# A change to a kernel

A Trainium2 kernel in raw Bass. Each change is traced through the code before it is run; then its result is given, and at the end why.

## The inputs

From the reference program:

~~~python
D_MODEL = 1024
BATCH = 1
SEQ = 128
DEPTH = 1
DEC_BATCH = 1
DEC_SEQ = 128
PAST_LEN = 128
GRID_W = 64
N_HEADS_ATT = 8
N_KV_HEADS = 2
GQA_GROUP = N_HEADS_ATT // N_KV_HEADS
DH_ATT = 64
D_ATT = N_HEADS_ATT * DH_ATT
ROPE_THETA = 10000.0
Q_BLOCK = 128
N_HEADS_M = 4
DH_M = 128
D_M = N_HEADS_M * DH_M
CHUNK = 128
D_MIX = D_ATT + D_M
N_GATE_COLS = 4 * N_HEADS_M
P_IN = D_ATT + 2 * N_KV_HEADS * DH_ATT + 4 * D_M + N_GATE_COLS
N_EXPERTS = 64
TOP_K = 8
N_GROUPS = 8
TOPK_GROUPS = 4
D_EXPERT = 256
ROUTED_SCALE = 2.5
TOKEN_BLOCK = 128
EPS = 1e-6
NEG_INIT = -1e30
kernel_name = "hybrid_mlstm_gqa_moe_diffusion_step"
_drawn_inputs = setup_inputs
def setup_inputs(seed: int = 0) -> dict:
    key = jax.random.key(seed)
    ks = jax.random.split(key, 32)
    nrm = lambda i, shape, s=1.0: jax.random.normal(ks[i], shape, jnp.float32) * s
    d = D_MODEL
    return {
        "x_prompt": nrm(0, (BATCH, SEQ, d)),
        "x_sample": nrm(1, (DEC_BATCH, DEC_SEQ, d)),
        "cache_attn_k": nrm(2, (DEC_BATCH, DEPTH, N_KV_HEADS, PAST_LEN, DH_ATT)),
        "cache_attn_v": nrm(3, (DEC_BATCH, DEPTH, N_KV_HEADS, PAST_LEN, DH_ATT)),
        "state_mlstm_c": nrm(4, (DEC_BATCH, DEPTH, 2, N_HEADS_M, DH_M, DH_M), 0.1),
        "state_mlstm_n": nrm(5, (DEC_BATCH, DEPTH, 2, N_HEADS_M, DH_M), 0.1),
        "state_mlstm_m": nrm(6, (DEC_BATCH, DEPTH, 2, N_HEADS_M), 0.5),
        "c": nrm(7, (DEC_BATCH, d)),
        "c_ctx": nrm(8, (d,)),
        "w_mod": nrm(9, (DEPTH, d, 6 * d), 0.3 * d ** -0.5),
        "b_mod": nrm(10, (DEPTH, 6 * d), 0.02),
        "norm1_w": 1.0 + nrm(11, (DEPTH, d), 0.05),
        "norm2_w": 1.0 + nrm(12, (DEPTH, d), 0.05),
        "w_in": nrm(13, (DEPTH, d, P_IN), d ** -0.5),
        "q_norm_w": 1.0 + nrm(14, (DEPTH, DH_ATT), 0.05),
        "k_norm_w": 1.0 + nrm(15, (DEPTH, DH_ATT), 0.05),
        "b_gates": nrm(16, (DEPTH, 2, 2, N_HEADS_M), 0.1) + jnp.array([0.0, 3.0], jnp.float32)[None, :, None, None],
        "m_norm_w": 1.0 + nrm(17, (DEPTH, D_M), 0.05),
        "w_out": nrm(18, (DEPTH, D_MIX, d), D_MIX ** -0.5),
        "router_w": nrm(19, (DEPTH, d, N_EXPERTS), d ** -0.5),
        "router_bias": nrm(20, (DEPTH, N_EXPERTS), 0.01),
        "w_gate": nrm(21, (DEPTH, N_EXPERTS, d, D_EXPERT), d ** -0.5),
        "w_up": nrm(22, (DEPTH, N_EXPERTS, d, D_EXPERT), d ** -0.5),
        "w_down": nrm(23, (DEPTH, N_EXPERTS, D_EXPERT, d), D_EXPERT ** -0.5),
        "ws_gate": nrm(24, (DEPTH, d, D_EXPERT), d ** -0.5),
        "ws_up": nrm(25, (DEPTH, d, D_EXPERT), d ** -0.5),
        "ws_down": nrm(26, (DEPTH, D_EXPERT, d), D_EXPERT ** -0.5),
    }
def setup_inputs(seed=0):
    import zlib
    import numpy as np
    out = dict(_drawn_inputs(seed))
    spreads = {}
    factors = {'cache_attn_k': 4.052,
     'cache_attn_v': 4.055,
     'state_mlstm_c': 5.06,
     'state_mlstm_n': 8.0,
     'state_mlstm_m': 7.33,
     'q_norm_w': 8.0,
     'm_norm_w': 8.0,
     'router_bias': 2.764}
    for name, (base, spread) in spreads.items():
        noise = np.random.default_rng([zlib.crc32(name.encode()), seed]).standard_normal(out[name].shape)
        drawn = base * np.exp(spread * noise) if base else spread * noise
        out[name] = __import__('jax').numpy.asarray(drawn.astype(out[name].dtype))
    for name, factor in factors.items():
        out[name] = (out[name] * factor).astype(out[name].dtype)
    return out
~~~

## The kernel

This version passes the check below. Parts that the changes do not touch are left out, as marked.

~~~python
from contextlib import ExitStack
import numpy as np
import concourse.bass as bass
from concourse import mybir
F32 = mybir.dt.float32
F32R = mybir.dt.float32r
I32 = mybir.dt.int32
ALU = mybir.AluOpType
ACT = mybir.ActivationFunctionType
AX = mybir.AxisListType
P = 128
NST = 2
D = 1024
# ... lines 14 to 17 left out
NE, TOPK, NG, TOPG = 64, 8, 8, 4
GE = NE // NG
FE = 256
JF = FE // P
# ... lines 22 to 33 left out
CAP = 64
SMALL = 32
N_FIXED, N_BIG = 8, 40
PAIR, QUAD = 2, 4
# ... lines 38 to 40 left out
NSLOT = 4
NTILE = 3 * NSLOT
# ... lines 43 to 48 left out
TURNS = 2
STEPS, GROUPS = 6 + 10 * TURNS, 3 + 5 * TURNS
CH = 4096
UNITS = NE // NSLOT
QUAD_UNITS = {12 // 2 * it + 2 + j for it in range(TURNS) for j in range(2)} | {UNITS - 2, UNITS - 1}
# ... lines 54 to 68 left out
PLACE, REPLACES, NTH = place_tiles()
def build(nc, t, o, overflow_at=CAP):
    ctx = ExitStack()
    with ctx:
        early = ExitStack()
        late = ExitStack()
        def sb(name, shape, dt=F32, where=ctx):
            return where.enter_context(nc.sbuf_tensor(name, shape, dt))
        def sem(name):
            return ctx.enter_context(nc.semaphore(name))
        def bc(ap, axis, shape):
            return ap.unsqueeze(axis).to_broadcast(shape)
        bank = [ctx.enter_context(nc.psum_tensor(f"bank{b}", [P, 512], F32)) for b in range(8)]
# ... lines 82 to 96 left out
        where, fills, drains, before = {}, {}, {}, {}
# ... lines 98 to 114 left out
        def evacuated(eng, name):
            eng.wait_ge(drained[where[name]], drains[name])
# ... lines 117 to 127 left out
        xt = sb("xt", [P, NST, D])
# ... lines 129 to 132 left out
        gb = sb("gb", [P, NST, D])
# ... lines 134 to 241 left out
        ptone = sb("ptone", [P, 2, NST * P], F32R, where=late)
        gslot = sb("gslot", [P, 2], where=late)
# ... lines 244 to 246 left out
        actT = sb("actT", [P, JF, 2 * CAP], where=late)
# ... lines 248 to 253 left out
        yhi = sb("yhi", [P, 2, 512], F32R, where=late)
        ylo = sb("ylo", [P, 2, 512], F32R, where=late)
# ... lines 256 to 260 left out
        outb = xn[:, :].rearrange("p (s d) -> p s d", s=NST)
# ... lines 262 to 289 left out
        kw_ready = sem("kw_ready")
# ... lines 291 to 297 stand in the diff
        sort_consts, place_ready, turns_filled, turns_copied = (
# ... lines 299 to 304 left out
        sg_filled, sg_copied = sem("sg_filled"), sem("sg_copied")
# ... lines 306 to 312 stand in the diff
        x_filled, x_copied = sem("xe_filled"), sem("xe_copied")
# ... lines 314 to 316 left out
        a_filled, a_copied = sem("a_filled"), sem("a_copied")
# ... lines 318 to 324 stand in the diff
            ins.then_inc(s, 1)
# ... lines 326 to 372 left out
        def rest_of_weights(eng, c):
            eng.wait_ge(w_upper, ORDER.index(c) + 1)
            eng.tensor_tensor(proj_rest(c), proj_weights(c), proj_upper(c).bitcast(F32),
                              ALU.subtract).then_inc(first_rest if c == 1 else w_rest, 1)
        WOUT_PARTS = [slice(0, 2), slice(2, 4), slice(4, 8)]
        def rest_of_wout(eng, part):
            eng.wait_ge(wout_upper, part + 1)
            v = WOUT_PARTS[part]
            eng.tensor_tensor(wout_lo[:, v, :], wout[:, v, :], wout_hi[:, v, :].bitcast(F32),
                              ALU.subtract).then_inc(wout_rest, 1)
# ... lines 383 to 394 left out
        down_dram = t["w_down"][0].rearrange("e (p j) n -> e p (j n)", j=JF)
        def tile_of(kind, par, part, j):
            return 4 * part + j if kind == QUAD else 6 * par + 2 * part + j
# ... lines 398 to 403 stand in the diff
        def weights_ready(pe, kind, par, part, j, unit, again):
            i = tile_of(kind, par, part, j)
            if again:
                pe.wait_ge(tile_loaded[i], unit * 16 + (PLACE.count(i) * 16 + 16))
            else:
                g = unit_of(kind, par, unit) * NTILE + i
                pe.wait_ge(tile_loaded[PLACE[g]], NTH[g] * 16)
        block = ctx.enter_context(nc.Block())
        @block.sync
        def _(sp):
            def chunk_free(i):
                if isinstance(last_use[i], str):
                    product(sp, last_use[i])
                else:
                    sp.wait_ge(chunk_used, last_use[i])
            def load_chunk(i):
                if i >= 4:
                    chunk_free(i - 4)
                for src, off, w in loads[i]:
                    kk, n = src.shape[1], src.shape[2]
                    dst = chunk(i)[:, 0:kk * w].rearrange("p (k n) -> p k n", k=kk)[:, :, off:off + n]
                    sp.dma_start(dst, src).then_inc(chunk_loaded[i % 4], 16)
            def load_wout(half, after):
                product(sp, after)
                v = slice(4 * half, 4 * half + 4)
                sp.dma_start(wout[:, v, :], t["w_out"][0].rearrange("(k p) n -> p k n", p=P)[:, v, :]).then_inc(wout_loaded[half], 16)
            sp.dma_start(ccol[:, 0, :], t["c_ctx"].rearrange("(p k) -> p k", k=KD)).then_inc(c_loaded, 16)
            sp.dma_start(ccol[:, 1, :], t["c"][0].rearrange("(p k) -> p k", k=KD)).then_inc(c_loaded, 16)
            def load_tile(g, e):
                unit, i = divmod(g, NTILE)
                part = i // 4 if unit in QUAD_UNITS else i % 6 // 2
                sp.dma_start(tile(PLACE[g]), (gate_dram, up_dram, down_dram)[part][e]).then_inc(tile_loaded[PLACE[g]], 16)
            def load_first(g):
                unit, i = divmod(g, NTILE)
# ... lines 438 to 457 left out
            sp.wait_ge(wout_half_used, 1)
            for i in (5, 6, 9, 10):
                load_first(i)
            sp.wait_ge(hm_ready, 2)
            sp.wait_ge(state_out, 16 * 6)
            load_first(2)
            product(sp, "y1b")
# ... lines 465 to 495 stand in the diff
                    released(REPLACES[g])
                    load_tile(g, experts[i % 4 if unit in QUAD_UNITS else 2 * (i // 6) + i % 2])
            def experts_of(unit):
                return [expert_at(NSLOT * unit + j) for j in range(NSLOT)]
            refill(1, range(NSLOT, 2 * NSLOT), first=len(FILL) - NTILE)
            sp.wait_ge(order_ready, 1)
            for unit in range(2, UNITS - 1):
                refill(unit, experts_of(unit))
# ... lines 504 to 530 stand in the diff
            with sp.If(cnt > overflow_at):
                refill_round(1)
                for r in range(2, ROUNDS):
# ... lines 534 to 541 stand in the diff
                then_wait(pool, "pool", pool_done, ins)
# ... lines 543 to 590 left out
            def load_max_rows(s):
                pool.dma_start(dec[s].rearrange("p (d h) q -> p d (h q)", d=2),
                               bm_dram[:, s, :, :].rearrange("d h q -> d (h q)").partition_broadcast(P)).then_inc(bm_loaded[s], 16)
# ... lines 594 to 605 stand in the diff
            pool.dma_start(gb[:, :, :], g1_dram.partition_broadcast(P)).then_inc(g1_loaded, 16)
# ... lines 607 to 610 left out
            pool.tensor_tensor(g2, g2, brow[:, 1, :], ALU.add).then_inc(g2_biased, 1)
# ... lines 612 to 618 stand in the diff
                               pattern=[[1, P]], channel_multiplier=-1).then_inc(late_consts, 1)
# ... lines 620 to 628 left out
            for it in range(TURNS):
                pool.memset(below_cap[:, 24 * it + 8:24 * it + 16], float(SMALL - CAP)).then_inc(sort_consts, 1)
# ... lines 631 to 643 left out
            for s in range(NST):
# ... lines 645 to 653 stand in the diff
            with pool.If(cnt > overflow_at):
                add_residual(1)
        @block.tensor
        def _(pe):
            mm = nc.tensor.matmul
# ... lines 659 to 938 left out
            mm(ps[0:NE, 0:1], chosen[:, 0, :].bitcast(F32), ones[:, 0:1], start=True, stop=False)
            complete("counts", mm(ps[0:NE, 0:1], chosen[:, 1, :].bitcast(F32), ones[:, 0:1], start=False, stop=True))
# ... lines 941 to 952 stand in the diff
                                 ident[0:MR, r:r + 1].to_broadcast([MR, P]), rsb[:, row, :], start=True, stop=True)
                    ins.then_inc(g2_spread, 1)
            def shared_up():
                pe.wait_ge(ws_loaded, 32)
                shared_product(bank[7], EW).then_inc(su_filled, 1)
# ... lines 958 to 983 left out
            def gather(q, group):
                if q == 0:
                    pe.wait_ge(one_ready, group + 1)
                    pe.wait_ge(posm_ready, 1)
                if q == 3:
                    pe.wait_ge(x_copied, group * 4 + 1)
# ... lines 990 to 1002 left out
            def gate_up(kind, par, n, unit, group, again, spread=False):
                w = P // kind
                opening = not again and unit == 0
                if par == 0:
                    pe.wait_ge(x_copied, group * 4 + (3 if opening else 4))
                    pe.wait_ge(t_copied, n + 1)
                for part in range(2):
                    for j in range(kind):
                        weights_ready(pe, kind, par, part, j, unit, again)
                    for k in range(KD):
                        if opening and par == 0 and part == 0 and k == 6:
                            pe.wait_ge(x_copied, group * 4 + 4)
                        for j in range(kind):
                            weights = weights_of(kind, par, part, j, unit, again).rearrange("p (k f) -> p k f", k=KD)
                            slots = slice(par * P + j * w, par * P + (j + 1) * w)
                            ins = mm(bank[6][j * w:(j + 1) * w, part * FE:(part + 1) * FE], xe[:, k, slots],
                                     weights[:, k, :], start=(k == 0), stop=(k == KD - 1))
                    ins.then_inc((gate_used, e_filled)[part], 1)
# ... lines 1021 to 1052 stand in the diff
                        pe.wait_ge(t_copied, n + 2)
                    for f in range(JF):
                        for j in range(kind):
                            weights = weights_of(kind, par, 2, j, unit, again).rearrange("p (j n) -> p j n", j=JF)
                            ins = mm(bank[4 + h][j * w:(j + 1) * w, :], actT[:, f, j * w:(j + 1) * w],
                                     weights[:, f, 512 * h:512 * h + 512], start=(f == 0), stop=(f == JF - 1))
                    ins.then_inc(y_filled, 1)
            def activations_turned(n_pair):
                pe.wait_ge(e_act, n_pair + 1)
# ... lines 1062 to 1064 left out
            def turn_slots():
# ... lines 1066 to 1072 left out
                mm(bank[3][0:1, NE:2 * NE], count_col[:, :], place[:, :], start=True, stop=True).then_inc(order_filled, 1)
# ... lines 1074 to 1078 left out
            def two_steps(kind, e, n, group, unit, following, gates=gate_s, before=True, starts=False, shared=None, ends=False,
                          again=False):
# ... lines 1081 to 1087 stand in the diff
                slots_to_tokens(kind, 1, e + kind, gates)
                if starts:
                    sort_slots()
                down(kind, 0, n, unit, group, last, again)
                if shared == "gate":
                    shared_gate()
                elif shared == "rest":
                    shared_up()
                gate_up(kind, 1, n + 1, unit, group, again, spread=ends)
# ... lines 1097 to 1103 stand in the diff
                    pe.wait_ge(sact_ready, 1)
                if not last:
                    gather(0, group + 1)
                activations_turned(n + 1)
                if ends:
                    combine(0, n, halves=(1,))
                if not last:
                    for q in range(1, 4):
                        gather(q, group + 1)
                if shared == "rest":
                    shared_down()
# ... lines 1115 to 1121 stand in the diff
                gather(2, 0)
                pe.wait_ge(gate_ready, 1)
# ... lines 1124 to 1128 left out
                for it in range(TURNS):
                    two_steps(QUAD, 24 * it + 8, 10 * it + 4, 5 * it + 2, 6 * it + 2, PAIR, shared=("gate", "rest")[it])
                    for i in range(4):
# ... lines 1132 to 1138 stand in the diff
                    gather(q, groups)
                slots_to_tokens(PAIR, 0, 0, gate_s)
                two_steps(PAIR, 0, steps, groups, units, PAIR, before=False, again=True)
# ... lines 1142 to 1158 stand in the diff
            act.dma_start(bnr[0:6 * KD, :], t["b_mod"][0].rearrange("(r q) -> r q", q=P)).then_inc(col_loaded, 16)
            act.dma_start(bnr[6 * KD:7 * KD, :], t["norm1_w"][0].rearrange("(r q) -> r q", q=P)).then_inc(col_loaded, 16)
            act.dma_start(bnr[7 * KD:8 * KD, :], t["norm2_w"][0].rearrange("(r q) -> r q", q=P)).then_inc(col_loaded, 16)
            act.dma_start(xt[:, 0, :], t["x_prompt"][0]).then_inc(x_loaded, 16)
            act.dma_start(xt[:, 1, :], t["x_sample"][0]).then_inc(x_loaded, 16)
            act.wait_ge(c_loaded, 32)
            A(cexp[:, :, :], ccol[:, :, :], ACT.Exp, scale=-1.0).then_inc(c_exp, 1)
            def token_norm():
                for s in range(NST):
                    act.wait_ge(x_loaded, 32)
                    A(xn[:, s * D:s * D + D], xt[:, s, :], ACT.Square, accum_out=ss[:, 0, s:s + 1]).then_inc(sq_ready, 1)
                act.wait_ge(ms_ready, 1)
# ... lines 1171 to 1180 stand in the diff
                act.wait_ge(x2_first, s + 1)
                act.wait_ge(x2_squared, (2, 5)[s])
                A(rstd[:, 1, s:s + 1], half_ss[:, s, 1 + s:2 + s], ACT.Sqrt, bias=first_ms[:, s:s + 1],
                  scale=1.0 / D).then_inc(x2_root, 1)
            def layer_input(s):
# ... lines 1186 to 1191 left out
                act.sem_inc(drained[where[f"x2T{s + 2}"]], 1)
            def copy_out(name, dst, cols_=slice(0, 512), src_shape=None, rows_=P, **kw_):
# ... lines 1194 to 1197 left out
                drain(name, A(dst, src, ACT.Copy, **kw_))
            def rows_out(name):
                ps = product(act, f"r{name}")
                drain(f"r{name}", A(rsb[:, MODS.index(name), :], ps[0:MR, 0:MW], ACT.Copy))
            def upper_weights(c):
# ... lines 1203 to 1205 left out
                A(proj_upper(c), proj_weights(c), ACT.Copy).then_inc(w_upper, 1)
# ... lines 1207 to 1209 left out
            def token_upper(b):
# ... lines 1211 to 1218 left out
                act.sem_inc(drained[where[f"xT{b}"]], 1)
            token_upper(0)
            act.wait_ge(chunk_loaded[proj_chunk[1] % 4], need[proj_chunk[1]])
            A(proj_upper(1)[:, 0:4, :], proj_weights(1)[:, 0:4, :], ACT.Copy).then_inc(w_upper, 1)
# ... lines 1223 to 1236 left out
            def softmax_exp(s):
# ... lines 1238 to 1250 left out
                act.wait_ge(drained[where[f"s{s}_{NH // per - 1}"]], drains[f"s{s}_{NH // per - 1}"])
                act.sem_inc(p_exp, 1)
# ... lines 1253 to 1298 left out
            def heads_transposed(s):
                ps = product(act, f"hm{s}")
                drain(f"hm{s}", A(mixed_hi[:, 4:8, s * P:s * P + P], ps[:, :].rearrange("p (a b) -> p a b", a=4), ACT.Copy))
            def upper_wout(part):
                act.wait_ge(wout_loaded[part // 2], 16)
# ... lines 1304 to 1307 left out
                A(wout_hi[:, v, :], wout[:, v, :], ACT.Copy).then_inc(wout_upper, 1)
# ... lines 1309 to 1321 left out
            for i in range(3):
                ps = product(act, f"c{i}")
                drain(f"c{i}", A(of_block(cst, i), block_of(ps, i), ACT.Copy))
# ... lines 1325 to 1348 left out
            def upper_tokens(s, a):
                ps = product(act, f"hb{s}_{a}")
                drain(f"hb{s}_{a}", A(hhi[:, s, :, 64 * a:64 * a + 64], ps[:, :].rearrange("p (q k) -> p k q", k=KD), ACT.Copy))
# ... lines 1352 to 1361 left out
            act.sem_inc(score_ready, 1)
# ... lines 1363 to 1374 left out
            def gathered(group, parts=range(4)):
                for q in parts:
# ... lines 1377 to 1383 stand in the diff
                    act.wait_ge(turns_filled, 1)
# ... lines 1385 to 1407 stand in the diff
                two_steps(2, 1)
                two_steps(4, 2, shared=True)
                with act.Fori(3, GROUPS - 1) as it:
                    two_steps(it * 2, it)
                two_steps(STEPS - 2, GROUPS - 1, last=True, ends=True)
            def later_round(r):
# ... lines 1414 to 1422 stand in the diff
                later_round(1)
# ... lines 1424 to 1430 stand in the diff
            def chain(ins):
# ... lines 1432 to 1438 left out
            def token_norm():
                dve.wait_ge(sq_ready, 2)
                V.tensor_scalar(ss[:, 0, :], ss[:, 0, :], 1.0 / D, EPS, ALU.mult, ALU.add).then_inc(ms_ready, 1)
# ... lines 1442 to 1446 left out
            def second_norm(s):
# ... lines 1448 to 1450 left out
                V.tensor_scalar(first_ms[:, s:s + 1], half_ss[:, s, 0:1], 1.0 / D, EPS, ALU.mult, ALU.add).then_inc(x2_first, 1)
# ... lines 1452 to 1456 left out
            def residual(s, n):
                if (s, n) == (0, 0):
                    dve.wait_ge(g1_loaded, 16)
# ... lines 1460 to 1465 stand in the diff
                ps = product(dve, f"r{name}")
                drain(f"r{name}", V.tensor_tensor(rsb[:, MODS.index(name), :], ps[0:MR, 0:MW], brow[:, name == "g2", :], ALU.add))
# ... lines 1468 to 1475 left out
            def mod_scale(name, i, mc, ac, ready):
                evacuated(dve, name)
                V.scalar_tensor_tensor(out=ac[:, :, :], in0=mc[:, 1, :, :], scalar=1.0,
                                       in1=bc(ncol[:, i, :], 2, [P, KD, NST]), op0=ALU.add, op1=ALU.mult).then_inc(ready, 1)
                dve.wait_ge(ready, 1)
            def layer_input(s):
                ps = product(dve, f"x2T{s}")
                for k in range(4):
                    V.tensor_scalar(hT[:, k, s * P:s * P + P], ps[:, k * P:k * P + P],
                                    acol2[:, k, s:s + 1], modc2[:, 0, k, s:s + 1], ALU.mult, ALU.add).then_inc(hT_low, 1)
                dve.wait_ge(hT_low, 4 * s + 4)
                V.sem_inc(drained[where[f"x2T{s}"]], 1)
# ... lines 1488 to 1503 left out
            V.sem_inc(x_upper[2], 1)
# ... lines 1505 to 1515 left out
            def token_rest(s):
                for b in (s, s + 2):
                    evacuated(dve, f"xT{b}")
                V.tensor_tensor(xlo[:, :, s * P:s * P + P], hT[:, :, s * P:s * P + P],
                                xhi[:, :, s * P:s * P + P].bitcast(F32), ALU.subtract).then_inc(x_rest, 1)
# ... lines 1521 to 1808 left out
            V.sem_inc(chosen_ready, 1)
# ... lines 1810 to 1844 left out
            def order_out():
                dve.wait_ge(order_filled, 1)
                V.tensor_copy(order_i[:, :], bank[3][0:1, 0:NE]).then_inc(order_ready, 1)
# ... lines 1848 to 1850 left out
                V.sem_inc(cnt_ready, 1)
            def sorted_out():
# ... lines 1853 to 1855 left out
                V.tensor_copy(gate_s[:, :, :, 0], bank[0][:, 2 * NE:4 * NE].rearrange("p (s e) -> p s e", s=NST)).then_inc(sorted_ready, 1)
                dve.wait_ge(sorted_ready, 1)
            def turned(kind, par, n):
                ps, w = bank[6 - 2 * par], P // kind
                dve.wait_ge(t_filled, n + 1)
                V.tensor_scalar(ptone[:, par, :], iota[:, :], ps[:, 1:2], None, ALU.is_equal)
# ... lines 1862 to 1868 stand in the diff
                V.tensor_copy(actT[:, :, :].rearrange("p a b -> p (a b)"), bank[6][:, 0:JF * 2 * CAP]).then_inc(a_copied, 1)
                if par == 0:
                    turned(kind, 1, n_pair + 1)
                    if starts:
# ... lines 1873 to 1891 stand in the diff
                V.tensor_tensor(sact[:, :, :], bank[7][:, :].rearrange("p (a b) -> p a b", a=JF), ssil[:, :, :],
                                ALU.mult).then_inc(sact_ready, 1)
            def first_round():
                turned(PAIR, 0, 0)
                two_steps(PAIR, 0, 0, PAIR, starts=True)
                two_steps(PAIR, 4, 2, QUAD)
                for it in range(TURNS):
# ... lines 1899 to 1905 stand in the diff
                if r == 1:
                    chain(V.tensor_tensor(posm_s[:, :, :], posm_s[:, :, :], bc(below_cap[:, :], 2, [P, NE, NST]), ALU.subtract))
                chain(V.tensor_scalar(posm_s[:, :, :], posm_s[:, :, :], -float(CAP), None, ALU.add))
                dve.wait_ge(t_filled, steps)
# ... lines 1910 to 1939 stand in the diff
def rope_table():
# ... lines 1941 to 1965 left out
~~~

## The check

Each version is built for the chip and then run in the instruction-level simulator with its race detector on. The run must end, and the outputs must be finite and agree with the reference within bounds. A version can fail by a data race, a semaphore race, a deadlock, NaN or inf, wrong values, a read of memory that it has not written, or a refusal by the build. The simulator fills memory that was never written with NaN and refuses most reads of bytes that still belong to an earlier tile.

## Change 1, to the kernel above

~~~diff
--- before.py
+++ after.py
@@ -291,7 +291,7 @@
         mw_loaded, state_out = sem("mw_loaded"), sem("state_out")
         h_ms, h_sd, o_sig, hm_ready = sem("h_ms"), sem("h_sd"), sem("o_sig"), sem("hm_ready")
         x1_ready = sem("x1_ready")
-        x1_quarter = sem("x1_quarter")
+        x1_quarter, x1_pool = sem("x1_quarter"), sem("x1_pool")
         score_ready, chosen_ready, posm_ready, cnt_ready = (
             sem("score_ready"), sem("chosen_ready"), sem("posm_ready"), sem("cnt_ready"))
         token_ids = sem("token_ids")
@@ -306,7 +306,7 @@
         dve_done, pool_done = sem("dve_done"), sem("pool_done")
         out_done = sem("out_done")
         tile_loaded = [sem(f"tile_loaded{i}") for i in range(NTILE + 4)]
-        last_columns = sem("last_columns")
+        last_columns = [sem(f"last_columns{i}") for i in range(2)]
         first_stream = sem("first_stream")
         g2_spread, g2_kept = sem("g2_spread"), sem("g2_kept")
         one_ready = sem("one_ready")
@@ -318,7 +318,7 @@
         y_filled, y_hi, y_lo = sem("y_filled"), sem("y_hi"), sem("y_lo")
         gate_ready, su_filled = sem("gate_ready"), sem("su_filled")
         c_used, all_done, scaled = sem("c_used"), sem("all_done"), sem("scaled")
-        final_ready = [[sem(f"final_ready{i}_{s}") for s in range(NST)] for i in range(2)]
+        final_ready = [sem(f"final_ready{s}") for s in range(NST)]
         seen = {"dve": 0, "pool": 0}
         def then_wait(eng, key, s, ins):
             seen[key] += 1
@@ -398,6 +398,17 @@
         def unit_of(kind, par, unit):
             return unit + par if kind == QUAD else unit
         FIRST_BANKS = (7, 0, 3, 4)
+        G2_BANKS = ((7, 4), (4, 5))
+        FINAL = (slice(512, 1024), slice(256, 512), slice(0, 256))
+        FINAL_BANK = (5, 4, 7)
+        N_FINAL = len(FINAL)
+        def final_out(i):
+            return bank[FINAL_BANK[i]][:, FINAL[i].start % 512:FINAL[i].start % 512 + FINAL[i].stop - FINAL[i].start]
+        def final_y(y, i):
+            return y[:, :, :].rearrange("p n c -> p (n c)")[:, FINAL[i]]
+        def final_acc(s, i):
+            n = FINAL[i].start // 512
+            return bank[2 * s + n][:, FINAL[i].start - 512 * n:FINAL[i].stop - 512 * n]
         def weights_of(kind, par, part, j, unit, again):
             i = tile_of(kind, par, part, j)
             return tile(i if again else PLACE[unit_of(kind, par, unit) * NTILE + i])
@@ -465,31 +476,32 @@
             for i in (7, 8, 11):
                 load_first(i)
             load_first(NTILE + 3)
-            sp.wait_ge(x1_ready, 4)
+            sp.wait_ge(x1_ready, 3)
+            sp.wait_ge(x1_pool, 1)
             load_first(NTILE + 2)
             product(sp, "x2T3")
             load_first(NTILE)
             sp.dma_start(ws[:, 2 * EW:3 * EW], t["ws_down"][0].rearrange("(p j) n -> p (j n)", j=JF)).then_inc(ws_loaded, 16)
             def expert_at(position):
                 return sp.value_load(order_i[0:1, bass.ds(position, 1)], min_val=0, max_val=NE - 1)
-            def after(step, part):
+            def after(step, part, more=0):
                 if part == 0:
                     sp.wait_ge(gate_used, step + 1)
                 elif part == 1:
                     sp.wait_ge(e_filled, step + 1)
                 else:
-                    sp.wait_ge(y_filled, step * 2 + 2)
+                    sp.wait_ge(y_filled, step * 2 + 2 + more)
             def released(g):
                 unit, i = divmod(g, NTILE)
                 if unit in QUAD_UNITS:
                     after(FIRST_STEP[unit], i // 4)
                 else:
                     after(FIRST_STEP[unit] + i // 6, i % 6 // 2)
-            def load_columns(g, e, h):
-                w = slice(512 * h, 512 * h + 512)
+            def load_columns(g, e, i):
+                w = FINAL[i]
                 ins = sp.dma_start(tile(PLACE[g]).rearrange("p (j n) -> p j n", j=JF)[:, :, w],
                                    down_dram[e].rearrange("p (j n) -> p j n", j=JF)[:, :, w])
-                ins.then_inc(last_columns if h == 1 else tile_loaded[PLACE[g]], 16)
+                ins.then_inc(last_columns[i] if i < 2 else tile_loaded[PLACE[g]], 16)
             def refill(unit, experts, first=0, end=NTILE):
                 for i in range(first, end):
                     g = unit * NTILE + i
@@ -504,27 +516,26 @@
             experts = experts_of(UNITS - 1)
             refill(UNITS - 1, experts, end=8)
             released(REPLACES[UNITS * NTILE - 1])
-            for h in (1, 0):
+            for i in range(N_FINAL):
                 for j in range(NSLOT):
-                    load_columns(UNITS * NTILE - NSLOT + j, experts[j], h)
+                    load_columns(UNITS * NTILE - NSLOT + j, experts[j], i)
             def refill_again(experts, n):
                 for i in range(NTILE):
                     if i % 2 == 0 and n is not None:
-                        after(n + i // 6, i % 6 // 2)
+                        after(n + i // 6, i % 6 // 2, more=1)
                     sp.dma_start(tile(i), (gate_dram, up_dram, down_dram)[i % 6 // 2][experts[2 * (i // 6) + i % 2]]).then_inc(
                         tile_loaded[i], 16)
             def refill_round(r):
                 before = STEPS - 2 + (r - 1) * (NE // 2)
                 if r == 1:
-                    after(STEPS - 1, 2)
+                    after(STEPS - 1, 2, more=1)
                     refill_again(experts_of(0), None)
                 with sp.Fori(1 if r == 1 else 0, UNITS) as g:
                     refill_again([expert_at(g * NSLOT + j) for j in range(NSLOT)], g * 2 + before)
             def store_outputs(turn):
-                for n, s in ((1, 1), (1, 0), (0, 1), (0, 0)):
-                    w = slice(512 * n, 512 * n + 512)
-                    sp.wait_ge(final_ready[1 - n][s], turn + 1)
-                    sp.dma_start(o["y_sample" if s else "y_prompt"][0][:, w], outb[:, s, w]).then_inc(out_done, 16)
+                for i, s in ((0, 1), (1, 1), (0, 0), (1, 0)) + (((2, 1),) if turn else ()) + ((2, 0),):
+                    sp.wait_ge(final_ready[s], N_FINAL * turn + i + 1)
+                    sp.dma_start(o["y_sample" if s else "y_prompt"][0][:, FINAL[i]], outb[:, s, FINAL[i]]).then_inc(out_done, 16)
             sp.wait_ge(cnt_ready, 1)
             cnt = sp.value_load(cint[0:1, 0:1], min_val=0, max_val=NST * P + CAP)
             store_outputs(0)
@@ -534,8 +545,8 @@
                     with sp.If(cnt > r * overflow_at):
                         refill_round(r)
                 store_outputs(1)
-                sp.wait_ge(out_done, 128)
-            sp.wait_ge(out_done, 64)
+                sp.wait_ge(out_done, 2 * 32 * N_FINAL)
+            sp.wait_ge(out_done, 32 * N_FINAL)
         @block.gpsimd
         def _(pool):
             def chain(ins):
@@ -594,12 +605,12 @@
             pool.wait_ge(x_rest, 2)
             pool.wait_ge(bm_stored, 32)
             load_max_rows(0)
-            load_max_rows(1)
             evacuated(pool, "rg1")
             for c in range(CT):
                 pool.dma_start(g1_dram[:, MW * c:MW * c + MW],
                                rsb[P // CT * c:P // CT * c + NST, MODS.index("g1"), :]).then_inc(g1_stored, 16)
             product(pool, "s1_3")
+            load_max_rows(1)
             pool.dma_start(mw[:, :], t["m_norm_w"][0].partition_broadcast(P)).then_inc(mw_loaded, 16)
             pool.wait_ge(g1_stored, 64)
             product(pool, "pv1")
@@ -612,7 +623,10 @@
             pool.dma_start(o["new_mlstm_c"][0, 0].rearrange("a h d e -> d (a h) e"), cst[:, :, 0:DM]).then_inc(state_out, 16)
             evacuated(pool, "nT")
             pool.dma_start(o["new_mlstm_n"][0, 0].rearrange("a h d -> (a h) d"), nst[:, :]).then_inc(state_out, 16)
-            pool.wait_ge(x1_ready, 4)
+            evacuated(pool, "y1_0")
+            pool.tensor_tensor(xt[:, 1, 0:512], xt[:, 1, 0:512], gb[:, 1, 0:512], ALU.add).then_inc(x1_pool, 1)
+            pool.wait_ge(x1_ready, 3)
+            pool.wait_ge(x1_quarter, 1)
             pool.wait_ge(state_out, 16 * 6)
             pool.memset(ones_r[:, :].bitcast(F32), 1.0).then_inc(late_consts, 1)
             pool.affine_select(out=up_to_tok[:, :], in_=ones[:, :], compare_op=ALU.is_ge, fill=0.0, base=0,
@@ -645,9 +659,9 @@
                 pool.iota(gate[:, s, :, 1], [[0, NE]], base=s * P + 1, channel_multiplier=1, **exact).then_inc(token_ids, 1)
                 pool.iota(gate_s[:, s, :, 1], [[0, NE]], base=s * P + 1, channel_multiplier=1, **exact).then_inc(token_ids, 1)
             def add_residual(turn):
-                w = slice(512, 1024)
-                pool.wait_ge(scaled, 4 * turn + 1)
-                pool.tensor_tensor(outb[:, 1, w], outb[:, 1, w], xt[:, 1, w], ALU.add).then_inc(final_ready[0][1], 1)
+                for i, w in enumerate(FINAL):
+                    pool.wait_ge(scaled, 2 * N_FINAL * turn + 2 * i + 1)
+                    pool.tensor_tensor(outb[:, 1, w], outb[:, 1, w], xt[:, 1, w], ALU.add).then_inc(final_ready[1], 1)
             pool.wait_ge(cnt_ready, 1)
             cnt = pool.value_load(cint[0:1, 0:1], min_val=0, max_val=NST * P + CAP)
             add_residual(0)
@@ -941,12 +955,12 @@
             acc = [[bank[0], bank[1]], [bank[2], bank[3]]]
             def shared_gate():
                 shared_product(bank[7], 0, (1,)).then_inc(sg_filled, 1)
-            def spread_g2():
+            def spread_g2(n):
                 row = MODS.index("g2")
-                for q, (s, n) in enumerate(((0, 0), (0, 1), (1, 0), (1, 1))):
-                    if q == 3:
+                for s in range(NST):
+                    ps = bank[G2_BANKS[n][s]]
+                    if (n, s) == (0, 1):
                         pe.wait_ge(g2_kept, 1)
-                    ps = bank[(7, 4, 5, 7)[q]]
                     for c in (2 * n, 2 * n + 1):
                         r = P // CT * c + s
                         ins = mm(ps[:, MW * (c - 2 * n):MW * (c - 2 * n + 1)],
@@ -1021,32 +1035,53 @@
                     if spread and part == 0:
                         pe.wait_ge(g2_biased, 1)
                         pe.wait_ge(y_lo, n * 2)
-                        spread_g2()
-            def combine(par, n_pair, first=False, final=False, halves=(0, 1)):
+                        spread_g2(1)
+                        spread_g2(0)
+            def combine(par, n_pair, first=False, halves=(0, 1), more=0):
                 for i in halves:
                     n = 1 - i
-                    pe.wait_ge(y_hi, n_pair * 2 + (i + 1))
-                    pe.wait_ge(y_lo, n_pair * 2 + (i + 1))
+                    pe.wait_ge(y_hi, n_pair * 2 + (i + 1) + more)
+                    pe.wait_ge(y_lo, n_pair * 2 + (i + 1) + more)
                     for s in range(NST):
                         for y in (yhi, ylo):
                             ins = mm(acc[s][n][:, :], ptone[:, par, s * P:s * P + P], y[:, n, :],
                                      start=(first and y is yhi), stop=False, skip_group_check=True)
-                    if final:
-                        ins.then_inc(all_done, 1)
-                    elif i == 1:
+                    if i == 1:
                         ins.then_inc(c_used, 1)
-            def down(kind, par, n, unit, group, last, again, ends=False):
+            def combine_final(i):
+                for y, ready in ((yhi, y_hi), (ylo, y_lo)):
+                    pe.wait_ge(ready, (STEPS - 1) * 2 + (i + 1))
+                    for s in range(NST):
+                        ins = mm(final_acc(s, i), ptone[:, 1, s * P:s * P + P], final_y(y, i),
+                                 start=False, stop=False, skip_group_check=True)
+                ins.then_inc(all_done, 1)
+            def down_final(unit):
+                w = P // QUAD
+                pe.wait_ge(a_copied, STEPS)
+                pe.wait_ge(g2_kept, 2 * NST)
+                for i, cols_ in enumerate(FINAL):
+                    if i < 2:
+                        pe.wait_ge(last_columns[i], 16 * NSLOT)
+                    else:
+                        for j in range(QUAD):
+                            weights_ready(pe, QUAD, 1, 2, j, unit, False)
+                    for f in range(JF):
+                        for j in range(QUAD):
+                            weights = weights_of(QUAD, 1, 2, j, unit, False).rearrange("p (j n) -> p j n", j=JF)
+                            ins = mm(final_out(i)[j * w:(j + 1) * w, :], actT[:, f, j * w:(j + 1) * w],
+                                     weights[:, f, cols_], start=(f == 0), stop=(f == JF - 1))
+                    ins.then_inc(y_filled, 1)
+                    if i == 1:
+                        combine_final(0)
+                        combine_final(1)
+                combine_final(2)
+            def down(kind, par, n, unit, group, last, again):
                 w = P // kind
                 for i, h in enumerate((1, 0)):
-                    if ends and i == 0:
-                        pe.wait_ge(last_columns, 16 * NSLOT)
-                    if i == (1 if ends else 0):
+                    if i == 0:
                         for j in range(kind):
                             weights_ready(pe, kind, par, 2, j, unit, again)
-                    if i == 0:
                         pe.wait_ge(a_copied, n + 1)
-                        if ends:
-                            pe.wait_ge(g2_kept, 3)
                         if par == 1 and not last:
                             pe.wait_ge(x_copied, group * 4 + 7)
                     elif par == 0:
@@ -1081,7 +1116,7 @@
                 last = following is None
                 gate_up(kind, 0, n, unit, group, again)
                 if before:
-                    combine(1, n - 1)
+                    combine(1, n - 1, more=int(again))
                 if starts:
                     turn_slots()
                 activations_turned(n)
@@ -1097,7 +1132,7 @@
                 if starts:
                     pe.wait_ge(sorted_ready, 1)
                     pe.wait_ge(cnt_ready, 1)
-                combine(0, n, starts, halves=(0,) if ends else (0, 1))
+                combine(0, n, starts, halves=(0,) if ends else (0, 1), more=int(again))
                 if shared == "gate":
                     pe.wait_ge(sg_copied, 1)
                 elif shared == "rest":
@@ -1115,7 +1150,10 @@
                 pe.wait_ge(a_copied, n + 2)
                 if not last:
                     slots_to_tokens(following, 0, e + 2 * kind, gate_s)
-                down(kind, 1, n + 1, unit, group, last, again, ends)
+                if ends:
+                    down_final(unit)
+                else:
+                    down(kind, 1, n + 1, unit, group, last, again)
             def first_round():
                 gather_first()
                 evacuated(pe, "counts")
@@ -1132,7 +1170,6 @@
                         two_steps(PAIR, 24 * it + 16 + 4 * i, 10 * it + 6 + 2 * i, 5 * it + 3 + i, 6 * it + 4 + i,
                                   PAIR if i < 3 else QUAD)
                 two_steps(QUAD, NE - 8, STEPS - 2, GROUPS - 1, NE // 4 - 2, None, ends=True)
-                combine(1, STEPS - 1, final=True)
             def later_round(r):
                 steps, groups, units = STEPS + (r - 1) * (NE // 2), GROUPS + (r - 1) * (NE // 4), (r - 1) * UNITS
                 for q in range(4):
@@ -1142,17 +1179,17 @@
                 with pe.Fori(1, NE // 4 - 1) as it:
                     two_steps(PAIR, it * 4, it * 2 + steps, it + groups, it + units, PAIR, again=True)
                 two_steps(PAIR, NE - 4, steps + NE // 2 - 2, groups + NE // 4 - 1, units + UNITS - 1, None, again=True)
-                combine(1, steps + NE // 2 - 1)
+                combine(1, steps + NE // 2 - 1, more=1)
                 pe.wait_ge(c_used, steps + NE // 2 - 1)
             first_round()
             cnt = pe.value_load(cint[0:1, 0:1], min_val=0, max_val=NST * P + CAP)
             with pe.If(cnt > overflow_at):
-                pe.wait_ge(scaled, 4)
+                pe.wait_ge(scaled, 2 * N_FINAL)
                 later_round(1)
                 for r in range(2, ROUNDS):
                     with pe.If(cnt > r * overflow_at):
                         later_round(r)
-                pe.sem_inc(all_done, 2)
+                pe.sem_inc(all_done, N_FINAL)
         @block.scalar
         def _(act):
             A = nc.scalar.activation
@@ -1171,10 +1208,10 @@
                 A(rstd[:, 0, :], ss[:, 0, :], ACT.Sqrt).then_inc(sd_ready, 1)
             def second_norm(s):
                 for n in range(2 + s):
-                    if (s, n) == (1, 1):
-                        act.wait_ge(x1_quarter, 1)
+                    if s == 1:
+                        act.wait_ge((x1_pool, x1_quarter, x1_ready)[n], (1, 1, 3)[n])
                     else:
-                        act.wait_ge(x1_ready, n + 1 if s == 0 else (3, None, 4)[n])
+                        act.wait_ge(x1_ready, n + 1)
                     w = ((slice(0, 512), slice(512, 1024)), (slice(0, 512), slice(512, 768), slice(768, 1024)))[s][n]
                     A(xnv[:, s, :, :].rearrange("p k q -> p (k q)")[:, w], xt[:, s, w], ACT.Square,
                       accum_out=half_ss[:, s, n:n + 1]).then_inc(x2_squared, 1)
@@ -1377,7 +1414,7 @@
                     act.wait_ge(x_filled, group * 4 + (q + 1))
                     A(xe[:, 2 * q:2 * q + 2, :], bank[(7, 4, 5, 7)[q]][:, :].rearrange("p (a b) -> p a b", a=2),
                       ACT.Copy).then_inc(x_copied, 1)
-            def pair(par, n_pair, group, last=False, starts=False):
+            def pair(par, n_pair, group, last=False, starts=False, ends=False, more=0):
                 act.wait_ge(e_filled, n_pair + 1)
                 A(sil[:, :], bank[6][:, 0:FE], ACT.Silu).then_inc(e_silu, 1)
                 if starts:
@@ -1385,23 +1422,29 @@
                     A(slots_turned[:, :, :].rearrange("p a b -> p (a b)"), bank[1][0:NE, :], ACT.Copy).then_inc(turns_copied, 1)
                 if par == 1 and not last:
                     gathered(group + 1)
+                if ends:
+                    for i in range(N_FINAL):
+                        act.wait_ge(y_filled, n_pair * 2 + (i + 1))
+                        A(final_y(yhi, i), final_out(i), ACT.Copy, scale=gslot[:, par:par + 1]).then_inc(y_hi, 1)
+                    return
                 for i, n in enumerate((1, 0)):
-                    act.wait_ge(y_filled, n_pair * 2 + (i + 1))
+                    act.wait_ge(y_filled, n_pair * 2 + (i + 1) + more)
                     A(yhi[:, n, :], bank[4 + n][:, :], ACT.Copy, scale=gslot[:, par:par + 1]).then_inc(y_hi, 1)
             def shared_gate():
                 act.wait_ge(sg_filled, 1)
                 A(ssil[:, 1, :], bank[7][:, NST * P:2 * NST * P], ACT.Silu).then_inc(sg_copied, 1)
-            def keep_g2():
-                for q in range(4):
-                    act.wait_ge(g2_spread, q + 1)
-                    A(gb[:, q // 2, 512 * (q % 2):512 * (q % 2) + 512], bank[(7, 4, 5, 7)[q]][:, :], ACT.Copy).then_inc(g2_kept, 1)
-            def two_steps(n, group, last=False, shared=False, starts=False, ends=False):
-                pair(0, n, group, last, starts)
+            def keep_g2(n, first):
+                for s in range(NST):
+                    act.wait_ge(g2_spread, first + s + 1)
+                    A(gb[:, s, 512 * n:512 * n + 512], bank[G2_BANKS[n][s]][:, :], ACT.Copy).then_inc(g2_kept, 1)
+            def two_steps(n, group, last=False, shared=False, starts=False, ends=False, more=0):
+                pair(0, n, group, last, starts, more=more)
                 if shared:
                     shared_gate()
                 if ends:
-                    keep_g2()
-                pair(1, n + 1, group, last)
+                    keep_g2(1, 0)
+                    keep_g2(0, NST)
+                pair(1, n + 1, group, last, ends=ends, more=more)
             def first_round():
                 gathered_first()
                 two_steps(0, 0, starts=True)
@@ -1414,9 +1457,11 @@
                 steps, groups = STEPS + (r - 1) * (NE // 2), GROUPS + (r - 1) * (NE // 4)
                 gathered(groups)
                 with act.Fori(0, NE // 4 - 1) as it:
-                    two_steps(it * 2 + steps, it + groups)
-                two_steps(steps + NE // 2 - 2, groups + NE // 4 - 1, last=True)
+                    two_steps(it * 2 + steps, it + groups, more=1)
+                two_steps(steps + NE // 2 - 2, groups + NE // 4 - 1, last=True, more=1)
             first_round()
+            act.wait_ge(final_ready[1], N_FINAL)
+            act.dma_start(o["y_sample"][0][:, FINAL[2]], outb[:, 1, FINAL[2]]).then_inc(out_done, 16)
             act.wait_ge(cnt_ready, 1)
             cnt = act.value_load(cint[0:1, 0:1], min_val=0, max_val=NST * P + CAP)
             with act.If(cnt > overflow_at):
@@ -1424,7 +1469,7 @@
                 for r in range(2, ROUNDS):
                     with act.If(cnt > r * overflow_at):
                         later_round(r)
-                act.wait_ge(y_hi, 2 * STEPS + NE)
+                act.wait_ge(y_hi, 2 * STEPS + NE + 1)
         @block.vector
         def _(dve):
             V = nc.vector
@@ -1460,6 +1505,8 @@
                 ps = product(dve, f"y{s}_{n}")
                 w = slice(512 * n, 512 * n + 512)
                 drain(f"y{s}_{n}", V.tensor_tensor(gb[:, s, w], ps[:, :], gb[:, s, w], ALU.mult))
+                if (s, n) == (1, 0):
+                    return
                 evacuated(dve, f"y{s}_{n}")
                 V.tensor_tensor(xt[:, s, w], xt[:, s, w], gb[:, s, w], ALU.add).then_inc(x1_ready, 1)
             def gate_rows_out(name):
@@ -1862,7 +1909,7 @@
                 for j in range(kind):
                     ins = V.tensor_copy(gslot[j * w:(j + 1) * w, par:par + 1], ps[j * w:(j + 1) * w, 2 * j:2 * j + 1])
                 ins.then_inc(t_copied, 1)
-            def pair(kind, par, e, n_pair, following, starts=False):
+            def pair(kind, par, e, n_pair, following, starts=False, ends=False, more=0):
                 dve.wait_ge(e_silu, n_pair + 1)
                 V.tensor_tensor(act_e[:, :], bank[6][:, FE:2 * FE], sil[:, :], ALU.mult).then_inc(e_act, 1)
                 dve.wait_ge(a_filled, n_pair + 1)
@@ -1873,19 +1920,36 @@
                         order_out()
                 elif following is not None:
                     turned(following, 0, n_pair + 1)
+                if ends:
+                    finish_all(par, n_pair)
+                    return
                 for i, n in enumerate((1, 0)):
-                    dve.wait_ge(y_hi, n_pair * 2 + (i + 1))
+                    dve.wait_ge(y_hi, n_pair * 2 + (i + 1) + more)
                     V.scalar_tensor_tensor(out=ylo[:, n, :], in0=bank[4 + n][:, :], scalar=gslot[:, par:par + 1],
                                            in1=yhi[:, n, :].bitcast(F32), op0=ALU.mult, op1=ALU.subtract).then_inc(y_lo, 1)
                 if par == 0 and following is not None:
                     if starts:
                         sorted_out()
                     one_hots(following, e + 2 * kind, posm_s)
-            def two_steps(kind, e, n, following, starts=False, shared=False):
-                pair(kind, 0, e, n, following, starts)
+            def finish_all(par, n_pair):
+                def rest(i):
+                    dve.wait_ge(y_hi, n_pair * 2 + (i + 1))
+                    V.scalar_tensor_tensor(out=final_y(ylo, i), in0=final_out(i), scalar=gslot[:, par:par + 1],
+                                           in1=final_y(yhi, i).bitcast(F32), op0=ALU.mult, op1=ALU.subtract).then_inc(y_lo, 1)
+                rest(0)
+                rest(1)
+                scale(0, 0)
+                scale(0, 1)
+                rest(2)
+                residual_out(0, 0)
+                scale(0, 2)
+                residual_out(0, 1)
+                residual_out(0, 2)
+            def two_steps(kind, e, n, following, starts=False, shared=False, ends=False, more=0):
+                pair(kind, 0, e, n, following, starts, more=more)
                 if shared:
                     shared_act()
-                pair(kind, 1, e, n + 1, following)
+                pair(kind, 1, e, n + 1, following, ends=ends, more=more)
             def shared_act():
                 dve.wait_ge(su_filled, 1)
                 dve.wait_ge(sg_copied, 1)
@@ -1899,7 +1963,7 @@
                     two_steps(QUAD, 24 * it + 8, 10 * it + 4, PAIR, shared=(it == 1))
                     for i in range(4):
                         two_steps(PAIR, 24 * it + 16 + 4 * i, 10 * it + 6 + 2 * i, PAIR if i < 3 else QUAD)
-                two_steps(QUAD, NE - 8, STEPS - 2, None)
+                two_steps(QUAD, NE - 8, STEPS - 2, None, ends=True)
             def later_round(r):
                 steps, groups = STEPS + (r - 1) * (NE // 2), GROUPS + (r - 1) * (NE // 4)
                 dve.wait_ge(one_ready, groups)
@@ -1910,30 +1974,27 @@
                 one_hots(PAIR, 0, posm_s)
                 turned(PAIR, 0, steps)
                 with dve.Fori(0, NE // 4 - 1) as it:
-                    two_steps(PAIR, it * 4, it * 2 + steps, PAIR)
-                two_steps(PAIR, NE - 4, steps + NE // 2 - 2, None)
-            halves = [slice(512, 1024), slice(0, 512)]
-            def finish(turn, i):
-                w = halves[i]
-                dve.wait_ge(g2_kept, 4)
-                dve.wait_ge(all_done, 2 * turn + i + 1)
+                    two_steps(PAIR, it * 4, it * 2 + steps, PAIR, more=1)
+                two_steps(PAIR, NE - 4, steps + NE // 2 - 2, None, more=1)
+            def scale(turn, i):
+                dve.wait_ge(g2_kept, 2 * NST)
+                dve.wait_ge(all_done, N_FINAL * turn + i + 1)
                 for s in (1, 0):
-                    V.tensor_tensor(outb[:, s, w], bank[2 * s + 1 - i][:, :], gb[:, s, w], ALU.mult).then_inc(scaled, 1)
-                for s in ((0,) if i == 0 else (1, 0)):
-                    dve.wait_ge(scaled, 4 * turn + 2 * i + 2 - s)
-                    V.tensor_tensor(outb[:, s, w], outb[:, s, w], xt[:, s, w], ALU.add).then_inc(final_ready[i][s], 1)
+                    V.tensor_tensor(outb[:, s, FINAL[i]], final_acc(s, i), gb[:, s, FINAL[i]], ALU.mult).then_inc(scaled, 1)
+            def residual_out(turn, i):
+                dve.wait_ge(scaled, 2 * N_FINAL * turn + 2 * i + 2)
+                V.tensor_tensor(outb[:, 0, FINAL[i]], outb[:, 0, FINAL[i]], xt[:, 0, FINAL[i]], ALU.add).then_inc(final_ready[0], 1)
             first_round()
-            for i in range(2):
-                finish(0, i)
             cnt = dve.value_load(cint[0:1, 0:1], min_val=0, max_val=NST * P + CAP)
             with dve.If(cnt > overflow_at):
                 later_round(1)
                 for r in range(2, ROUNDS):
                     with dve.If(cnt > r * overflow_at):
                         later_round(r)
-                dve.wait_ge(out_done, 64)
-                for i in range(2):
-                    finish(1, i)
+                dve.wait_ge(out_done, 32 * N_FINAL)
+                for i in range(N_FINAL):
+                    scale(1, i)
+                    residual_out(1, i)
 _OUTS = [("y_prompt", (1, P, D)), ("y_sample", (1, P, D)), ("new_attn_k", (1, 1, NKV, P, DH)),
          ("new_attn_v", (1, 1, NKV, P, DH)), ("new_mlstm_c", (1, 1, 2, NM, DM, DM)),
          ("new_mlstm_n", (1, 1, 2, NM, DM)), ("new_mlstm_m", (1, 1, 2, NM))]
~~~

### Trace

**Step 1. Hunks in order.**
1. New semaphore `x1_pool`. `last_columns` becomes two semaphores. `final_ready` becomes one per stream.
2. New constants: `G2_BANKS=((7,4),(4,5))`, `FINAL` = 512:1024, 256:512, 0:256, `FINAL_BANK=(5,4,7)`. New views `final_out`, `final_y`, `final_acc`.
3. SP: `x1_ready` 4→3 plus `x1_pool`; `after(more)`; three column loads; six-piece stores; `out_done` totals 96/192.
4. Pool: `load_max_rows(1)` moves after `product(pool,"s1_3")`; new add into `xt[:,1,0:512]`; `add_residual` in three pieces.
5. PE: `spread_g2(n)` gets new banks; `combine(more)`; new `combine_final` and `down_final`; `down` loses `ends`; overflow counts change.
6. ACT: `second_norm` waits; final copies into `yhi`; `keep_g2(n,first)`; a new store of `y_sample[:,0:256]`.
7. DVE: `residual(1,0)` returns early; new `finish_all`, `scale`, `residual_out`.

**Step 2. Numbers.** STEPS=26, GROUPS=13, UNITS=16. The last `two_steps` has n=24, QUAD, `ends=True`. Before step m, `y_filled`, `y_hi` and `y_lo` each stand at 2m. Step 24 takes them to 49 (bank 5, h=1) and 50 (bank 4, h=0). Step 25 now gives 51, 52, 53, one more than before, which `more=1` covers in later rounds.

**Step 3. The `x1` split.** `residual(1,0)` no longer increments, so `x1_ready` counts (0,0)=1, (0,1)=2 and the last quarter=3. ACT for s=1 waits `x1_pool≥1`, `x1_quarter≥1`, `x1_ready≥3`, which matches. The Pool add follows `evacuated(pool,"y1_0")`, the drain attached to the DVE multiply that writes `gb[:,1,0:512]`. All operands are in SBUF, so GpSimd may take them. Pool's following writes come after `x1_ready≥3` and `x1_quarter≥1`. The code that increments the quarters is left out.

**Step 4. `load_max_rows(1)` moved later.** Can it form a cycle? Only if product `s1_3` needs `bm_loaded[1]`. The waiter of that semaphore is left out. The move also changes when `dec[1]` is written; its readers are left out too.

**Step 5. `spread_g2` banks on PE.** `gate_up(QUAD,1,25,…,spread=True)` after part 0 waits `g2_biased≥1` and `y_lo≥50`. That means DVE has finished both reads of step 24's banks 5 and 4. Each of those reads waited on `y_hi`, so the ACT reads are finished as well.
- `spread_g2(1)`: s=0 writes bank 4 (`g2_spread`=1), s=1 writes bank 5 (=2).
- `spread_g2(0)`: s=0 writes bank 7 (=3); s=1 waits `g2_kept≥1`, then writes bank 4 (=4).

Is the rewrite of bank 4 ordered after its reader? `keep_g2(1,0)` s=0 copies bank 4 and gives `g2_kept`=1, so that wait closes it. Bank 7 was also the first spread target before, and its last reader (gather copies) is covered by `x_copied≥52` in `gate_up` par 0.

**Step 6. `keep_g2` and cycles.** ACT waits `g2_spread` 1, 2, 3, 4 and reads banks 4, 5, 7, 4 into `gb[:,0,512:]`, `gb[:,1,512:]`, `gb[:,0,:512]`, `gb[:,1,:512]`. The columns agree with `c in (2n,2n+1)`. ACT runs `pair(0,24)`, then `keep_g2`, then waits `e_filled≥26`. PE needs `g2_kept≥1` only after producing `g2_spread`=3, so no cycle arises. Pool's read of `gb[:,1,0:512]` precedes the overwrite through `x1_pool`, ACT's `second_norm`, and ACT's later program.

**Step 7. `down_final` writes.** It waits `a_copied≥26` and `g2_kept≥4`, so banks 4, 5 and 7 are free.
- i=0: bank 5 columns 0:512, after `last_columns[0]≥64` (four DMAs, full count).
- i=1: 256%512=256, so bank 4 columns 256:512, after `last_columns[1]≥64`.
- i=2: bank 7 columns 0:256, after `weights_ready`; still one increment of 16 per tile on `tile_loaded`.

Each piece has its own bank and each j its own 32-partition quadrant, with `start` at f=0. No group clears another's bits. The weight slices are 512, 256 and 256 wide, matching the outputs.

**Step 8. `yhi`/`ylo` reuse.** ACT writes `final_y(yhi,0)` (flat 512:1024, n=1) after `y_filled≥51`. The last readers were `combine(0,24)` halves (0,) and (1,), earlier matmuls on PE. The Trainium skill, "TensorE: Matmul & The Clock Gate", states that matmuls complete in program order, so the increment on the later matmul covers those reads. DVE's step-24 reads of `yhi` are covered by PE's `y_lo≥50`. DVE `rest(i)` waits `y_hi≥51+i`, so it never reads a bank together with ACT's copy of the same piece.

**Step 9. `combine_final` against `scale`.** The accumulator views are:
- `final_acc(s,0)` = bank 2s+1, whole.
- `final_acc(s,1)` = bank 2s, columns 256:512.
- `final_acc(s,2)` = bank 2s, columns 0:256.

Pieces 1 and 2 therefore share banks 0 and 2. Is DVE's read of piece 1 ordered against PE's write of piece 2?

PE order: `combine_final(0)` (`all_done`=1), `combine_final(1)` (=2), down i=2 (`y_filled`=53), `combine_final(2)`. The last one first waits `y_hi≥53`, then issues `mm(final_acc(s,2),…,yhi)` into banks 0 and 2. Only afterwards does it wait `y_lo≥53`.

DVE order: `rest(0)`, `rest(1)`, `scale(0,0)`, `scale(0,1)`, `rest(2)`. `scale(0,1)` waits `g2_kept≥4` and `all_done≥2`, then reads bank 2 and bank 0 at 256:512 on all 128 partitions.

`y_hi`=53 comes from ACT alone, after `y_filled≥53`; nothing from DVE's `scale(0,1)` feeds it. The `ylo` matmuls are behind `rest(2)` and so behind `scale(0,1)` in DVE's queue, but the `yhi` matmuls are not. In the other direction `scale(0,1)` waits only for `all_done≥2`, which precedes those matmuls. The PE write to bank 0/2 columns 0:256 and the DVE read of columns 256:512 are unordered.

The Trainium skill, "PSUM — Partial Sum Buffer", states that two engines on one bank and quadrant collide even at disjoint columns, and that guards go by bank, not by address. The old code read whole banks per half (`bank[2*s+1-i]`), so it had no such sharing. The timing may also overlap: both start after `all_done`=2. This is a PSUM bank conflict on the main path.

**Step 10. Remaining counts.** `scaled`: piece i gives 2i+1 (s=1) and 2i+2 (s=0). Pool waits 2i+1 and `residual_out` waits 2i+2, which match. `final_ready[s]` reaches 1, 2, 3. Turn 0 has five SP stores and one ACT store: 96 = 32·3. Turn 1 has six SP stores: 192. In the overflow branch `y_hi≥2·26+64+1=117` and `combine(1,25+…,more=1)` agree with the offset. PE waits `scaled≥6` before reusing the accumulators. No deadlock appears in these.

**Step 11. Weighing.** Counts, shapes and operands close. The moved `load_max_rows(1)` cannot be judged from the printed lines. The one fault traced is the missing order between `scale(0,1)` and the `yhi` matmuls of `combine_final(2)` in banks 0 and 2, present on every run. The bytes are disjoint, so a pass would follow only if bank sharing went unchecked. The forecast is a data race by PSUM bank conflict.

Verdict before the run: it fails with a data race (chance of passing: 27 in 100).

### Result

The version failed with a data race.

~~~text
PsumBankConflict: PSUM bank conflict (core 0): PE WRITE(bank0) and the earlier DVE READ(bank0) both use PSUM bank 0, partitions 0-31, and nothing orders them: the earlier instruction is DVE instruction #469 and engine PE is only synchronized with DVE instructions through #465.
Prior Instruction I-9489 : DVE TensorTensor out=[dt.float32@xn_set+256:[[2048, 128], [1, 256]]] in=[dt.float32@bank0_set+256:[[512, 128], [1, 256]], dt.float32@gb_set+256:[[2048, 128], [1, 256]]] op=AluOpType.mult  update:S[scaled]++1
Current Instruction I-5514 :  PE Matmult wait:S[y_hi]>=53 out=[dt.float32@bank0_set:[[512, 128], [1, 256]]] in=[dt.float32r@yhi_set:[[1024, 128], [1, 256]], dt.float32r@ptone_set+256:[[512, 128], [1, 128]]] start_tensor_calc=False stop_tensor_calc=False tile_size=(128, 128) tile_position=(0, 0) 
~~~

## Trying a fix

Step 9 found this: the DVE read of bank0 at column 256 is `scale(0, 1)`, and the PE matmul behind `y_hi` >= 53 opens `combine_final(2)`. PE must first wait for `scaled` at 4, which covers banks 0 and 2.

~~~diff
--- before.py
+++ after.py
@@ -1075,4 +1075,5 @@
                         combine_final(0)
                         combine_final(1)
+                pe.wait_ge(scaled, 4)
                 combine_final(2)
             def down(kind, par, n, unit, group, last, again):
~~~

`scale(0, 0)` and `scale(0, 1)` bring `scaled` to 4 and need only `all_done` at 2 and `g2_kept` at 4, both given before the new wait, so no cycle forms. The later increments follow `all_done` at 3, hence the wait. Pieces 0 and 1 use different accumulator banks. The remaining risk is a second fault in left-out lines, such as the moved `load_max_rows(1)` or the Pool addition. Chance of passing: 85 in 100.

The patched version passed the check.

The run confirms that `pe.wait_ge(scaled, 4)` before `combine_final(2)` removes the conflict and that no second fault stops the check; the patched version was not run on a chip. The patch cures the fault. It gives up the overlap of the `yhi` matmuls of piece 2 with `scale(0, 1)`. The `ylo` matmuls already came after it through `rest(2)`. The moved `load_max_rows(1)` and the Pool addition passed with the rest and were not tested alone.

## Why change 1 failed

The Trainium skill, "PSUM — Partial Sum Buffer", gives the deciding rule: accesses by two engines to one bank and quadrant need an order between them even at disjoint columns. Before the change, the earlier `finish` read whole banks that the other half's `combine` did not write, so finishing one half could overlap the other safely. A chip would be harmed when the two overlap: that page reports `PSUM_COLLISION` and wrong read data (not run here).

The trace in hindsight. Step 9 decided the case, and it holds. Steps 3 and 4 rested on left-out lines (the quarter increments, the waiter of `bm_loaded[1]`, the readers of `dec[1]`); step 5 partly did too, for bank 7's last reader. The patched version keeps all of these unchanged and passes, so the simulator found no fault there. Step 11's doubt is settled: the checker tracks bank sharing at disjoint columns.

To carry over. When a PSUM accumulator is split into column pieces finished one after another, map each piece to its bank, and check that the first matmul into a later piece is ordered, by its own wait or through a chain of waits, after the other engine's read of any earlier piece in the same bank and quadrant, unless that read itself waits for the later piece's matmuls.
